# A change to a kernel

A Trainium2 kernel in raw Bass. Each change is traced through the code before it is run; then its result is given, and at the end why.

## The inputs

From the reference program:

~~~python
D_MODEL = 1024
BATCH = 1
SEQ = 1024
DEPTH = 1
DEC_BATCH = 8
DEC_SEQ = 4
PAST_LEN = 256
PAGE_SIZE = 128
H_M = 4
DH_M = 128
W_M = H_M * DH_M
CHUNK = 64
F_BIAS_LO = 3.0
F_BIAS_HI = 6.0
H_D = 4
DQK_D = 64
DV_D = 2 * DQK_D
W_D = H_D * DV_D
Q_BLOCK = 128
D_FF = 2816
CONV_W = 3
EPS = 1e-6
IN_SIZES = (W_M, W_M, W_M, W_M, 2 * H_M, H_D * 2 * DQK_D, H_D * 2 * DQK_D, W_D, D_MODEL, D_MODEL)
D_IN = 4 * W_M + 2 * H_M + 2 * H_D * 2 * DQK_D + W_D + 2 * D_MODEL
kernel_name = 'hybrid_mlstm_diffattn_convffn_step'
~~~

The reference program's inputs, by name, type and shape:

~~~text
x_prompt: float32 [1, 1024, 1024]
x_sample: float32 [8, 4, 1024]
c_prompt: float32 [1, 1024]
c_sample: float32 [8, 1024]
cache_k: float32 [1, 20, 128, 4, 128]
cache_v: float32 [1, 20, 128, 4, 128]
page_table: int32 [8, 2]
state_C: float32 [1, 8, 4, 128, 128]
state_n: float32 [1, 8, 4, 128]
state_m: float32 [1, 8, 4]
state_conv: float32 [1, 8, 2, 2816]
w_ada: float32 [1, 1024, 6144]
b_ada: float32 [1, 6144]
g_pre_mix: float32 [1, 1024]
g_post_mix: float32 [1, 1024]
w_in: float32 [1, 1024, 5640]
b_if: float32 [1, 8]
g_mlstm: float32 [1, 512]
lambda_q1: float32 [1, 64]
lambda_k1: float32 [1, 64]
lambda_q2: float32 [1, 64]
lambda_k2: float32 [1, 64]
g_diff: float32 [1, 512]
w_proj_m: float32 [1, 512, 1024]
w_proj_d: float32 [1, 512, 1024]
w_out: float32 [1, 1024, 1024]
g_pre_ffn: float32 [1, 1024]
g_post_ffn: float32 [1, 1024]
w_up: float32 [1, 1024, 5632]
conv_w: float32 [1, 3, 2816]
conv_b: float32 [1, 2816]
w_down: float32 [1, 2816, 1024]
~~~

## The kernel

This version passes the check below. Parts that the changes do not touch are left out, as marked.

~~~python
import math
from contextlib import ExitStack
import concourse.bass as bass
from concourse import mybir
from concourse.alu_op_type import AluOpType as ALU
ACT = mybir.ActivationFunctionType
F32 = mybir.dt.float32
F32R = mybir.dt.float32r
I32 = mybir.dt.int32
AX_X = mybir.AxisListType.X
P = 128
D_MODEL, SEQ, DEC_B, DEC_T, PAST, PAGE = 1024, 1024, 8, 4, 256, 128
H, DH, DQK, D_FF, CONV_W = 4, 128, 64, 2816, 3
W_MIX = H * DH
D_IN = 4 * W_MIX + 2 * H + 3 * W_MIX + 2 * D_MODEL
EPS = 1e-6
LAM_INIT = 0.8 - 0.6 * math.exp(0.0)
NEG = -1e30
TS = DEC_B * DEC_T
T = SEQ + TS
NTB, TB = 3, T // 3
KT = D_MODEL // P
NCH = SEQ // P
NTT = NCH + 1
FT = D_FF // P
NPG = PAST // PAGE
CW = 2048
NC_ = 256
ADA_CHUNKS = 6 * D_MODEL // NC_
TOK_C = TS + 1
# ... lines 31 to 40 left out
def build(nc, ins, outs):
    I, O = ins, outs
    base = ExitStack()
    cur = [base]
    base.enter_context(nc.allow_non_contiguous_dma(reason="a few columns of 32 to 1024 elements"))
    def sb(name, shape, dt=F32):
        return cur[0].enter_context(nc.sbuf_tensor(name, shape, dt))
    def sem(name):
        return base.enter_context(nc.semaphore(name))
# ... lines 50 to 58 left out
    GATES = scratch("gate_scratch", (2, TOK_C, D_MODEL))
# ... lines 60 to 66 left out
    X1 = scratch("x1_scratch", (T, D_MODEL))
    ps = base.enter_context(nc.psum_tensor("ps", [P, 8, 512], F32))
    w_raw = sb("w_raw", [P, 2, CW])
    w_hi = sb("w_hi", [P, 2, CW], F32R)
    w_lo = sb("w_lo", [P, 2, CW], F32R)
    ident = sb("ident", [P, P])
# ... lines 73 to 80 left out
    minus_half = sb("minus_half", [P, NTT])
# ... lines 82 to 86 left out
    acts_hi = sb("acts_hi", [P, KT, T], F32R)
    acts_lo_at = nc.sbuf_base
    acts_lo = sb("acts_lo", [P, KT, T], F32R)
# ... lines 90 to 92 left out
    tile_done = sem("tile_done")
# ... lines 94 to 104 left out
    def load_chunk(sp, slot, src, kt, split_before=None):
# ... lines 106 to 122 left out
        for n, (k, wi, ai) in enumerate(order):
# ... lines 124 to 181 left out
    def tile_rows(t):
        return P if t < NCH else TS
    def kt2(ap):
        return ap.rearrange("p (b k) n -> p b k n", b=2)
    def of_tokens(which, t):
        A = ada_t[:, which]
        return A[:, :, TS:TS + 1].broadcast_to((P, KT, P)) if t < NCH else A[:, :, 0:TS]
    def transposed_banks(b, r):
        return ps[:, b:b + 2, :].rearrange("p b (k n) -> p b k n", k=4)[:, :, :, 0:r]
    with ExitStack() as scope:
        cur[0] = scope
        XS = 4
        WS = 4
        NCOND = DEC_B + 1
# ... lines 196 to 237 left out
        BA, BT, BG_, A_END = 6, 7, NC_, 16
# ... lines 239 to 761 left out
    with ExitStack() as scope:
        cur[0] = scope
# ... lines 764 to 769 left out
        mix = sb("mix", [P, 2, NCH, DH])
# ... lines 771 to 775 left out
        BS, BO, BT, BZ = 0, 4, 5, 7
# ... lines 777 to 781 left out
        with nc.Block() as block:
# ... lines 783 to 822 left out
            def _(pool):
                retire(pool, early_sems)
                for h in range(H):
                    pool.wait_ge(a_ms, h + 1)
                    pool.tensor_tensor(ssq[:, h % 2, 1, :], ssq[:, h % 2, 0, :], minus_half[:, 0:NCH], ALU.pow).then_inc(o_rstd, 1)
# ... lines 828 to 938 left out
            def _(pe):
# ... lines 940 to 1014 left out
                for q in range(5):
                    tr = pe.transpose(ps[:, BZ, q * 32:(q + 1) * 32], row_in[:, q, :], ident[0:32, 0:32])
# ... lines 1017 to 1052 left out
    NEWC = NPG * PAGE
    NK = NEWC + TS
# ... lines 1055 to 1069 left out
        for n, (k, wi, ai) in enumerate(order):
# ... lines 1071 to 1078 left out
    def gate_weights(sp, t):
        n = behind(t)
        if n is not None and n + 2 < PROJ0 + 2:
            if n + 2 < PROJ0:
                load_chunk(sp, n % 2, w_cols(I["w_in"][0], GATE_COL + (n + 2 - GATE0) * NC_), KT, n + 1)
            else:
                src = (I["w_proj_m"][0], I["w_proj_d"][0])[n % 2].rearrange("(k p) n -> p k n", p=P)
                load_chunk(sp, n % 2, src[:, :, 0:CW // 4], W_MIX // P, n + 1)
    with ExitStack() as scope:
        cur[0] = scope
# ... lines 1089 to 1095 left out
        C = big
# ... lines 1097 to 1130 left out
        with nc.Block() as block:
            @block.sync
            def _(sp):
# ... lines 1134 to 1172 left out
            def _(pool):
                pos.done(pool.memset(at[:], 0.0), "at0")
                pos.done(pool.memset(q_pad[:], 0.0), "q0")
                pos.done(pool.memset(mq_pad[:], 0.0), "mq0")
                dvs.wait(pool, "o_ms")
                pos.done(pool.tensor_tensor(o_s[:, 2:3], o_s[:, 1:2], minus_half[:, 0:1], ALU.pow), "pow_o")
                dvs.wait(pool, "ms")
                pos.done(pool.tensor_tensor(nq[:, 3:4], nq[:, 2:3], minus_half[:, 0:1], ALU.pow), "pow_h")
            @block.scalar
            def _(act):
# ... lines 1183 to 1224 left out
                for m in range(2):
                    acs.done(act.activation(e_s[:, m, :], ps[:, 2 + m, 0:NK], ACT.Exp, bias=sm[:, 2 + m:3 + m], scale=SCALE_D,
                                            accum_out=sm[:, m:m + 1]), f"exp{m}")
# ... lines 1228 to 1244 left out
            def _(dve):
# ... lines 1246 to 1344 left out
            def _(pe):
# ... lines 1346 to 1352 left out
                for n, z in enumerate((Z_DK, Z_DV, Z_MK, Z_MV, Z_MQ)):
                    for h in range(H):
                        tr = pe.matmul(ps[quad(h), n // 4, n % 4 * P:(n % 4 + 1) * P], zs[:, z + h, :], ident[:], start=True, stop=True,
                                       skip_group_check=True)
# ... lines 1357 to 1375 left out
                def k_transposes(b):
# ... lines 1377 to 1379 left out
                    for g in range(NPG):
                        for h in range(H):
                            tr = pe.transpose(ps[:, 4 * (b % 2) + g, h * P:(h + 1) * P], k_pg[:, b % 2, g, h * P:(h + 1) * P], ident[:])
# ... lines 1383 to 1406 left out
                for h in range(H):
                    tr = pe.matmul(ps[quad(h), 1, 0:TS], e_s[quad(h), 0, NEWC:NK], ident[quad(h), quad(h)], start=True, stop=True,
                                   skip_group_check=True)
# ... lines 1410 to 1432 left out
                for b in B8:
# ... lines 1434 to 1438 left out
                    for h in range(H):
                        tr = pe.transpose(ps[:, b % 2, h * P:(h + 1) * P], C[:, b, h, :], ident[:])
# ... lines 1441 to 1489 left out
    M_AT = nc.sbuf_base
# ... lines 1491 to 1495 left out
    with ExitStack() as scope:
        cur[0] = scope
# ... lines 1498 to 1510 left out
        mix = sb("mix_m", [P, 2, H, DH])
# ... lines 1512 to 1515 left out
        BK, BV, BS, BN, BC, BO, BG = 0, 1, 2, 3, 5, 1, 7
# ... lines 1517 to 1528 left out
        with nc.Block() as block:
            @block.sync
            def _(sp):
# ... lines 1532 to 1564 left out
            def _(pool):
                def exponents(c):
                    s = c % LS
                    pool.wait_ge(n_l[s], 80 * (c // LS + 1))
                    npo.done(pool.tensor_tensor(g_bc[:, s], mask_s[:].unsqueeze(1).broadcast_to((P, H, P)), g_bc[:, s], ALU.subtract), ("neg", c))
                    npo.wait(pool, ("neg", c))
                    npo.done(pool.tensor_tensor(g_bc[:, s], g_bc[:, s], over(col(Q_A, c), P), ALU.add), ("nega", c))
                def state_query(c):
                    npo.done(pool.tensor_tensor(i_bc[:, c % LS], i_bc[:, c % LS], mq[:, c % LS], ALU.mult), ("qi", c))
                exponents(0)
                exponents(1)
                state_query(1)
                for c in CH:
                    if c + 1 < NCH:
                        ndv.wait(pool, ("st", c))
                        npo.done(pool.tensor_tensor(c_dec[:], c_st[:, 1 - c % 2], decay_p[:].rearrange("p (h c) -> p h c", h=H)[:, :, c + 1]
                                                    .unsqueeze(2).broadcast_to((P, H, PV1)), ALU.mult), ("cd", c + 1))
                    ndv.wait(pool, ("ms", c))
                    npo.done(pool.tensor_tensor(den[:, c % 2, 3, :], den[:, c % 2, 2, :], minus_half[:, 0:H], ALU.pow), ("pow", c))
                    if c + 2 < NCH:
                        exponents(c + 2)
                        state_query(c + 2)
            @block.scalar
            def _(act):
# ... lines 1589 to 1634 left out
            def _(dve):
# ... lines 1636 to 1700 left out
            def _(pe):
                def prepare(c):
# ... lines 1703 to 1706 left out
                    for h in range(H):
                        tr = pe.transpose(ps[:, BK, h * P:(h + 1) * P], mk[:, s, h], ident[:])
# ... lines 1709 to 1713 left out
                    for h in range(H):
                        tr = pe.transpose(ps[:, BV, h * P:(h + 1) * P], mv[:, s, h], ident[:])
# ... lines 1716 to 1721 left out
                def out_tr(c):
# ... lines 1723 to 1726 left out
                    for h in range(H):
                        tr = pe.transpose(ps[:, BO, h * P:(h + 1) * P], mix[:, c % 2, h], ident[:])
# ... lines 1729 to 1763 left out
                for h in range(H):
                    tr = pe.transpose(ps[:, BK, h * P:(h + 1) * P], c_st[:, NCH % 2, h, 0:DH], ident[:])
# ... lines 1766 to 1787 left out
    def x1_rows(t):
        return X1[t * P:t * P + tile_rows(t), :]
    mg_hi = nc.alloc_sbuf_tensor_at("mg_hi", [P, KT, T], F32R, offset=M_AT)
    mg_lo = nc.alloc_sbuf_tensor_at("mg_lo", [P, KT, T], F32R, offset=BRANCH_AT)
    YS = 3
    xw_hi = nc.alloc_sbuf_tensor_at("w_out_hi", [P, 2, CW], F32R, offset=acts_hi_at)
    xw_lo = nc.alloc_sbuf_tensor_at("w_out_lo", [P, 2, CW], F32R, offset=acts_hi_at + 8 * CW)
    yr = nc.alloc_sbuf_tensor_at("yr_mix", [P, YS, D_MODEL], F32, offset=acts_lo_at)
    xr = nc.alloc_sbuf_tensor_at("xr_mix", [P, 2, D_MODEL], F32, offset=acts_lo_at + 4 * YS * D_MODEL)
    hs = nc.alloc_sbuf_tensor_at("hs", [P, 2, D_MODEL], F32, offset=acts_lo_at + 4 * (YS + 2) * D_MODEL)
    sqr = nc.alloc_sbuf_tensor_at("sqr_mix", [P, D_MODEL], mybir.dt.bfloat16, offset=acts_lo_at + 4 * (YS + 4) * D_MODEL)
    gain_loaded = sem("gain_loaded")
    xr_loaded = [sem("xr_loaded0"), sem("xr_loaded1")]
    yr_ss, yr_v, yr_rstd = sem("yr_ss"), sem("yr_v"), sem("yr_rstd")
    yr_g, yr_x = sem("yr_g"), sem("yr_x")
    yr_stored = [sem(f"yr_stored{s}") for s in range(YS)]
    h_ss, h_v, h_rstd = sem("h_ss"), sem("h_v"), sem("h_rstd")
    h_s, h_tp, h_m = sem("h_scaled"), sem("h_tp"), sem("h_mul")
    h_aff, h_hi, h_lo = sem("h_shifted"), sem("h_hi"), sem("h_lo")
    def first_token(t):
        return t * P if t < NCH else T - P
    def token_rows(t):
        return slice(0, P) if t < NCH else slice(P - TS, P)
    def cols_of(t):
        return slice(t * P, t * P + tile_rows(t))
    with ExitStack() as scope:
        cur[0] = scope
        sb("merged_home", [P, 2 * KT * T])
        h_a = nc.alloc_sbuf_tensor_at("h_a", [P, 2, KT, P], F32, offset=nc.sbuf_base)
        gate = [sb("gate_m", [P, T]), sb("gate_d", [P, T])]
        gain = sb("gain_mix", [P, 2, D_MODEL])
        stats = sb("stats_mix", [P, NTT, 6])
        BH = 6
        def y_banks(t):
            return ps[token_rows(t), 2 * (t % 3):2 * (t % 3) + 2, :]
        def halves(ap):
            return ap.rearrange("p (b n) -> p b n", b=2)
        def stat(t, i):
            return stats[token_rows(t), t, i:i + 1]
        with nc.Block() as block:
            @block.sync
            def _(sp):
# ... lines 1830 to 1839 left out
                for g in range(2):
                    src = (I["w_proj_m"][0], I["w_proj_d"][0])[g].rearrange("(k p) n -> p k n", p=P)
# ... lines 1842 to 1868 left out
            def _(pool):
                def h_shift(t):
                    r = tile_rows(t)
                    pool.wait_ge(h_m, t + 1)
                    pool.tensor_tensor(h_a[:, t % 2, :, 0:r], h_a[:, t % 2, :, 0:r], of_tokens(3, t), ALU.add).then_inc(h_aff, 1)
                for t in range(NTT):
                    half = minus_half[token_rows(t), 0:1]
                    pool.wait_ge(yr_v, t + 1)
                    pool.tensor_tensor(stat(t, 2), stat(t, 1), half, ALU.pow).then_inc(yr_rstd, 1)
                    pool.wait_ge(yr_rstd, t + 1)
                    if t:
                        h_shift(t - 1)
                        pool.wait_ge(h_aff, t)
                    pool.wait_ge(h_v, t + 1)
                    pool.tensor_tensor(stat(t, 5), stat(t, 4), half, ALU.pow).then_inc(h_rstd, 1)
                    pool.wait_ge(h_rstd, t + 1)
                h_shift(NTT - 1)
            @block.scalar
            def _(act):
# ... lines 1888 to 1904 left out
                def y_square(t):
                    act.wait_ge(tile_done, TILE5 + HALF_OF[t, 1])
                    if t:
                        act.wait_ge(h_ss, t)
                    act.activation(halves(sqr[token_rows(t)]), y_banks(t), ACT.Square, accum_out=stat(t, 0)).then_inc(yr_ss, 1)
                def h_square(t):
                    act.wait_ge(yr_x, t + 1)
                    act.wait_ge(yr_ss, t + 1)
                    act.activation(sqr[token_rows(t)], yr[token_rows(t), t % YS, :], ACT.Square, accum_out=stat(t, 3)).then_inc(h_ss, 1)
                def h_scale(t):
                    act.wait_ge(h_rstd, t + 1)
                    if t >= 2:
                        act.wait_ge(h_tp, t - 1)
                    act.activation(hs[token_rows(t), t % 2, :], yr[token_rows(t), t % YS, :], ACT.Copy, scale=stat(t, 5)).then_inc(h_s, 1)
                def h_up(t):
                    act.wait_ge(h_aff, t + 1)
                    act.activation(mg_hi[:, :, cols_of(t)], h_a[:, t % 2, :, 0:tile_rows(t)], ACT.Copy).then_inc(h_hi, 1)
# ... lines 1922 to 1932 left out
            def _(dve):
# ... lines 1934 to 1963 left out
                def y_stat(t):
                    dve.wait_ge(yr_ss, t + 1)
                    dve.tensor_scalar(stat(t, 1), stat(t, 0), 1.0 / D_MODEL, EPS, ALU.mult, ALU.add).then_inc(yr_v, 1)
                def y_out(t):
                    r = token_rows(t)
                    y = yr[r, t % YS, :]
                    dve.wait_ge(yr_rstd, t + 1)
                    if t >= YS:
                        dve.wait_ge(yr_stored[t % YS], 16 * (t // YS))
                        dve.wait_ge(h_s, t - YS + 1)
                    dve.scalar_tensor_tensor(out=halves(y), in0=y_banks(t), scalar=stat(t, 2), in1=halves(gain[r, t // NCH, :]),
                                             op0=ALU.mult, op1=ALU.mult).then_inc(yr_g, 1)
                    dve.wait_ge(xr_loaded[t % 2], 16 * (t // 2 + 1))
                    dve.wait_ge(yr_g, t + 1)
                    dve.tensor_tensor(y, y, xr[r, t % 2, :], ALU.add).then_inc(yr_x, 1)
                def h_stat(t):
                    dve.wait_ge(h_ss, t + 1)
                    dve.tensor_scalar(stat(t, 4), stat(t, 3), 1.0 / D_MODEL, EPS, ALU.mult, ALU.add).then_inc(h_v, 1)
                def h_mul(t):
                    r = tile_rows(t)
                    dve.wait_ge(h_tp, t + 1)
                    if t >= 2:
                        dve.wait_ge(h_lo, t - 1)
                    dve.tensor_tensor(kt2(h_a[:, t % 2, :, 0:r]), transposed_banks(BH, r), kt2(of_tokens(2, t)), ALU.mult).then_inc(h_m, 1)
                def h_low(t):
                    dve.wait_ge(h_hi, t + 1)
                    dve.tensor_tensor(mg_lo[:, :, cols_of(t)], h_a[:, t % 2, :, 0:tile_rows(t)], mg_hi[:, :, cols_of(t)].bitcast(F32),
                                      ALU.subtract).then_inc(h_lo, 1)
# ... lines 1992 to 2005 left out
            def _(pe):
# ... lines 2007 to 2013 left out
                def y_part(t, bank, cols, whi, wlo, ks):
                    c0 = first_token(t)
                    for k in ks:
                        for n, (wi, ai) in enumerate(((0, 0), (1, 0), (0, 1))):
                            w = (whi, wlo)[wi].rearrange("p s (k n) -> p s k n", k=KT)[:, :, k, :]
                            mm = pe.matmul(ps[:, bank, cols].rearrange("p (s n) -> p s n", n=NC_), (mg_hi, mg_lo)[ai][:, k, c0:c0 + P], w,
                                           start=(k == 0 and n == 0), stop=(k == KT - 1 and n == 2), skip_group_check=True)
                    return mm
                def chunk_part(t, c, ks):
                    return y_part(t, 2 * t, slice(c * NC_, (c + 1) * NC_), w_hi[:, c:c + 1, :], w_lo[:, c:c + 1, :], ks)
                def half_tile(t, hf):
                    w = ((w_hi, w_lo), (xw_hi, xw_lo))[hf]
                    y_part(t, 2 * (t % 3) + hf, slice(0, 2 * NC_), w[0][:], w[1][:], range(KT)).then_inc(tile_done, 1)
# ... lines 2027 to 2035 left out
                for t in range(2):
                    chunk_part(t, 1, range(KT)).then_inc(tile_done, 1)
# ... lines 2038 to 2041 left out
                def h_cols(t):
                    r, rows = tile_rows(t), token_rows(t)
                    pe.wait_ge(h_s, t + 1)
                    if t:
                        pe.wait_ge(h_m, t)
                    for k in range(KT):
                        tr = pe.transpose(ps[:, BH + k // 4, k % 4 * P:k % 4 * P + r], hs[rows, t % 2, k * P:(k + 1) * P], ident[rows, rows])
                    tr.then_inc(h_tp, 1)
                for t in range(2, NTT):
                    if t >= 3:
                        pe.wait_ge(yr_g, t - 2)
                    half_tile(t, 0)
                    half_tile(t, 1)
                    if t == 2:
                        h_cols(0)
                    h_cols(t - 1)
                def up_part(j, b):
                    w = [x[:, 0, :].rearrange("p (k n) -> p k n", k=KT) for x in (w_hi, w_lo)]
                    order = products(KT)
                    for n, (k, wi, ai) in enumerate(order):
                        mm = pe.matmul(ps[:, 3 * j + b, 0:TB], w[wi][:, k, j * P:(j + 1) * P], (mg_hi, mg_lo)[ai][:, k, b * TB:(b + 1) * TB],
# ... lines 2063 to 2065 left out
                pe.wait_ge(yr_g, NTT - 2)
                pe.wait_ge(h_lo, 6)
                up_part(0, 0)
                up_part(0, 1)
                h_cols(NTT - 1)
                pe.wait_ge(yr_g, NTT)
                up_part(1, 0)
                up_part(1, 1)
# ... lines 2074 to 2282 stand in the diff
    a_evac = sem("a_evac")
    a_state = sem("a_state")
    a_kept = sem("a_kept")
    f_conv = sem("f_conv")
# ... lines 2287 to 2292 stand in the diff
    with ExitStack() as outer:
        cur[0] = outer
        low = [acts_hi_at]
        def below(name, shape, dt=F32):
            t = nc.alloc_sbuf_tensor_at(name, shape, dt, offset=low[0])
            low[0] += (4 * math.prod(shape[1:]) + 31) // 32 * 32
            assert low[0] <= M_AT
            return t
        f_t = below("f_t", [P, KT, T])
        last_vals = below("last_vals", [P, FT, TAIL * (1 + DEC_B)])
        with ExitStack() as scope:
            cur[0] = scope
            sb("h2_home", [P, 2 * KT * T])
            g_hi = below("g_hi_t", [P, 2, T], F32R)
# ... lines 2307 to 2312 stand in the diff
            def parts(buf, b):
                return [(buf[:, TAIL:TAIL + 2 * TB].rearrange("p (b t) -> p b t", b=2), ps[:, b:b + 2, 0:TB]),
                        (buf[:, TAIL + 2 * TB:TAIL + SEQ], ps[:, b + 2, 0:EDGE]),
# ... lines 2316 to 2324 stand in the diff
                        for q in range(2):
                            i = m + 1 + q
                            n = FFN0 + 3 * m + 3 * q + 2
                            load_chunk(sp, q % 2, up_chunk(i, 0), KT, n - 1)
# ... lines 2329 to 2334 stand in the diff
                        pool.memset(a_ext[j][:, 0:TAIL], 0.0).then_inc(a_state, 1)
                    for k in range(KT):
                        pool.memset(f_t[:, k, :], 0.0).then_inc(f_add, 1)
                    def pair(i, first):
                        for j in range(2):
# ... lines 2340 to 2343 left out
                            pool.tensor_copy(seqs(a_ext[j])[:, :, 0:TAIL],
                                             ff_t[:, bass.ds(f, 1), 0:16].rearrange("p f (b w) -> p (f b) w", b=DEC_B))\
                                .then_inc(a_state, 1)
                        for j in range(2):
                            n = 2 * i + j
                            pool.wait_ge(a_evac, 3 * n + 3)
                            keep = last_vals[:, bass.ds(2 * i + j, 1), :].rearrange("p f n -> p (f n)")
                            pool.tensor_copy(keep[:, 0:TAIL], a_ext[j][:, SEQ:SEQ + TAIL]).then_inc(a_kept, 1)
                            pool.tensor_copy(keep[:, TAIL:].rearrange("p (b w) -> p b w", b=DEC_B),
                                             seqs(a_ext[j])[:, :, DEC_T:DEC_T + TAIL]).then_inc(a_kept, 1)
                    pair(0, True)
# ... lines 2355 to 2360 stand in the diff
                def _(act):
                    def a_tile(i, j, tile, first):
                        act.wait_ge(tile_done, tile)
                        if not first:
                            act.wait_ge(f_conv, 3 * (2 * i + j) - 3)
                            act.wait_ge(a_kept, 2 * (2 * i + j) - 2)
                        for dst, src in parts(a_ext[j], 3 * j):
                            act.activation(dst, src, ACT.Copy).then_inc(a_evac, 1)
                    def gelu(i, j):
                        act.wait_ge(f_conv, 3 * (2 * i + j) + 3)
                        act.activation(conv[j][:, TAIL:AX], conv[j][:, TAIL:AX], ACT.Gelu_apprx_tanh).then_inc(f_gelu, 1)
                    def g_up(i, j, tiles):
                        act.wait_ge(f_mul, 3 * (2 * i + j) + 3)
                        if tiles is not None:
                            act.wait_ge(tile_done, tiles)
                        act.activation(g_hi[:, j, 0:SEQ], conv[j][:, TAIL:TAIL + SEQ], ACT.Copy).then_inc(g_hi_s, 1)
                        act.activation(g_hi[:, j, SEQ:T].rearrange("p (b t) -> p b t", b=DEC_B), seqs(conv[j])[:, :, TAIL:],
                                       ACT.Copy).then_inc(g_hi_s, 1)
# ... lines 2379 to 2385 left out
                    def pair(i, q, loads):
                        t0 = tiles_at(i)
# ... lines 2388 to 2392 left out
                        gelu(i, 1)
                        split_hi(act, (q + 1) % 2, loads[2], t0 + 10)
                        g_up(i, 0, t0 + 10)
                        g_up(i, 1, None)
                    with act.Fori(0, 2 * (NPAIR // 2) - 1, 2) as m:
# ... lines 2398 to 2403 stand in the diff
                        n = 2 * i + j
                        if w == 0:
                            dve.wait_ge(a_evac, 3 * n + 3)
                            dve.wait_ge(a_state, n + 3)
                            if not first:
                                dve.wait_ge(g_hi_s, 4 * i - 2 + 2 * j)
                                dve.wait_ge(g_lo_s, 4 * i - 2 + 2 * j)
                        out = conv[j][:, TAIL:AX]
                        src = a_ext[j][:, w:AX - TAIL + w]
                        f = 2 * i + j
                        if w == 0:
                            ins_ = dve.tensor_scalar(out, src, conv_weight(f, 0), conv_weight(f, CONV_W), ALU.mult, ALU.add)
                        else:
                            dve.wait_ge(f_conv, 3 * n + w)
                            ins_ = dve.scalar_tensor_tensor(out=out, in0=src, scalar=conv_weight(f, w), in1=out,
                                                            op0=ALU.mult, op1=ALU.add)
                        ins_.then_inc(f_conv, 1)
                    def mul_b(i, j, tile):
                        dve.wait_ge(tile_done, tile)
                        dve.wait_ge(f_gelu, 2 * i + j + 1)
                        for dst, src in parts(conv[j], 3 * j):
                            dve.tensor_tensor(dst, dst, src, ALU.mult).then_inc(f_mul, 1)
                    def g_low(i, j):
                        n = 2 * i + j
                        dve.wait_ge(g_hi_s, 2 * n + 1)
                        dve.tensor_tensor(g_lo[:, j, 0:SEQ], conv[j][:, TAIL:TAIL + SEQ], g_hi[:, j, 0:SEQ].bitcast(F32),
                                          ALU.subtract).then_inc(g_lo_s, 1)
                        dve.wait_ge(g_hi_s, 2 * n + 2)
                        dve.tensor_tensor(g_lo[:, j, SEQ:T].rearrange("p (b t) -> p b t", b=DEC_B), seqs(conv[j])[:, :, TAIL:],
                                          g_hi[:, j, SEQ:T].rearrange("p (b t) -> p b t", b=DEC_B).bitcast(F32),
                                          ALU.subtract).then_inc(g_lo_s, 1)
                    def add_down(k, tile, adds):
                        dve.wait_ge(tile_done, tile)
                        dve.wait_ge(f_add, adds)
                        dve.tensor_tensor(by_bank(f_t[:, k, :]), by_bank(f_t[:, k, :]), banks(3 * (k % 2)), ALU.add)\
                            .then_inc(f_add, 1)
# ... lines 2440 to 2448 left out
                    dve.wait_ge(f_add, KT)
                    def pair(i, q, n):
                        t0 = tiles_at(i)
# ... lines 2452 to 2454 left out
                        for k in range(KT):
                            add_down(k, t0 + 3 + k, KT * (i - 1) + k + 1)
# ... lines 2457 to 2459 left out
                                split_lo(dve, q % 2, n + 1)
                        split_lo(dve, (q + 1) % 2, n + 2)
                        for j in range(2):
                            mul_b(i, j, t0 + 11 + j)
                            g_low(i, j)
# ... lines 2465 to 2472 stand in the diff
                        pe.wait_ge(g_lo_s, 4 * i + 4)
                        for k in range(KT):
                            if k < 2:
                                pe.wait_ge(left, counts[k])
                            else:
                                pe.wait_ge(f_add, KT * (i + 1) + k - 1)
                            gemm_tile(pe, slot, 2, D_MODEL, k, g_hi, g_lo, 3 * (k % 2))
                    def pair(i, q, n):
                        pe.wait_ge(w_lo_ready, n + 1)
                        for j in range(2):
                            pe.wait_ge(f_mul, 6 * i - 3 + 3 * j)
                            gemm_tile(pe, q % 2, KT, NC_, j, mg_hi, mg_lo, 3 * j)
                        pe.wait_ge(w_lo_ready, n + 2)
                        down(i - 1, (q + 1) % 2, a_evac, (6 * i + 3, 6 * i + 6))
                        pe.wait_ge(w_lo_ready, n + 3)
                        for j in range(2):
                            pe.wait_ge(f_add, KT * (i + 1) - 1 + j)
                            gemm_tile(pe, q % 2, KT, NC_, j, mg_hi, mg_lo, 3 * j)
                    pe.wait_ge(w_lo_ready, FFN0 + 2)
                    for j in range(2):
                        pe.wait_ge(a_evac, 3 * j + 3)
                        gemm_tile(pe, 1, KT, NC_, j, mg_hi, mg_lo, 3 * j)
# ... lines 2495 to 2503 stand in the diff
    ("k_prompt", (1, 1, SEQ, H, 2 * DQK)), ("v_prompt", (1, 1, SEQ, H, DH)),
    ("C_prompt", (1, 1, H, DH, DH)), ("n_prompt", (1, 1, H, DH)), ("m_prompt", (1, 1, H)),
    ("conv_prompt", (1, 1, CONV_W - 1, D_FF)),
    ("k_sample", (1, DEC_B, DEC_T, H, 2 * DQK)), ("v_sample", (1, DEC_B, DEC_T, H, DH)),
    ("C_sample", (1, DEC_B, H, DH, DH)), ("n_sample", (1, DEC_B, H, DH)), ("m_sample", (1, DEC_B, H)),
    ("conv_sample", (1, DEC_B, CONV_W - 1, D_FF)),
]
def kernel(**inputs):
# ... lines 2512 to 2517 left out
    for name, a in inputs.items():
        a = _np.ascontiguousarray(a)
        arrays[f"in_{name}"] = a
        ins[name] = nc.dram_tensor(f"in_{name}", a.shape, _mybir.dt.from_np(a.dtype), kind="ExternalInput").ap()
    for name, shape in _OUTS:
        outs[name] = nc.dram_tensor(f"out_{name}", shape, F32, kind="ExternalOutput").ap()
    build(nc, ins, outs)
    r = _run(nc, [arrays], core_ids=[0])
    return tuple(r.results[0][f"out_{name}"] for name, _ in _OUTS)
~~~

## The check

Each version is built for the chip and then run in the instruction-level simulator with its race detector on. The run must end, and the outputs must be finite and agree with the reference within bounds. A version can fail by a data race, a semaphore race, a deadlock, NaN or inf, wrong values, a read of memory that it has not written, or a refusal by the build. The simulator fills memory that was never written with NaN and refuses most reads of bytes that still belong to an earlier tile. The race detector takes semaphore waits and drains, with what follows from them, as order. Queue order serves between TensorE's matmuls and transposes, except in the row-tile case below; on another engine it does not order a compute instruction's write after an earlier compute instruction's read, whatever the distance. It also counts as data races, when nothing orders them, two engines on one PSUM bank and 32-partition quadrant, reads included; two matmuls from different row tiles of one tiling mode into one bank and quadrant; and two Pool instructions in which different Q7 cores both read or both write the same 16 partitions, the cores being counted from each operand's start partition. A wait on an engine's compute instruction covers its earlier compute instructions. Most reads of SBUF or PSUM bytes last written under another tensor's name are refused, padding included.

## Change 1, to the kernel above

~~~diff
--- before.py
+++ after.py
@@ -2074,209 +2074,6 @@
                 pe.wait_ge(h_lo, NTT)
                 for j in range(2):
                     up_part(j, 2).then_inc(tile_done, 1)
-    def post_norm(i, y_t, x_src, dst, last_vals=None):
-        nm = ("mix", "ffn")[i]
-        gain_loaded = sem(f"gain_loaded_{nm}")
-        xr_loaded = [sem(f"xr_loaded_{nm}{s}") for s in range(2)]
-        yr_tp = sem(f"yr_tp_{nm}")
-        yr_ss = sem(f"yr_ss_{nm}")
-        yr_v = sem(f"yr_v_{nm}")
-        yr_rstd = sem(f"yr_rstd_{nm}")
-        yr_g = sem(f"yr_g_{nm}")
-        yr_x = sem(f"yr_x_{nm}")
-        yr_stored = [sem(f"yr_stored_{nm}{s}") for s in range(2)]
-        if i == 0:
-            h_ss, h_v, h_rstd = sem("h_ss"), sem("h_v"), sem("h_rstd")
-            h_s, h_tp, h_m = sem("h_scaled"), sem("h_tp"), sem("h_mul")
-            h_aff, h_hi, h_lo = sem("h_shifted"), sem("h_hi"), sem("h_lo")
-        else:
-            lv_tp, lv_rows = sem("lv_tp"), sem("lv_rows")
-        with ExitStack() as scope:
-            cur[0] = scope
-            gain = sb(f"gain_{nm}", [P, 2, D_MODEL])
-            xr = sb(f"xr_{nm}", [P, 2, D_MODEL])
-            YS = 4
-            yr = sb(f"yr_{nm}", [P, YS, D_MODEL])
-            sqr = sb(f"sqr_{nm}", [P, D_MODEL], mybir.dt.bfloat16)
-            stats = sb(f"stats_{nm}", [P, NTT, 6])
-            if i == 0:
-                hs = sb("hs", [P, 2, D_MODEL])
-                h_a = sb("h_a", [P, 2, KT, P])
-            else:
-                lv = sb("last_rows", [18, D_FF])
-            NB = 2 if i == 0 else 4
-            def halves(b, r):
-                return ps[0:r, b:b + 2, :]
-            def rows2(ap, r):
-                return ap[0:r].rearrange("p (b n) -> p b n", b=2)
-            with nc.Block() as block:
-                @block.sync
-                def _(sp):
-                    sp.dma_start(gain[:, 0, :], GATES[i, TS:TS + 1, :].broadcast_to((P, D_MODEL))).then_inc(gain_loaded, 16)
-                    sp.dma_start(gain[0:TS, 1, :], GATES[i, 0:TS, :]).then_inc(gain_loaded, 16)
-                    for t in range(NTT + 1):
-                        if t < NTT:
-                            if t >= 2:
-                                sp.wait_ge(yr_x, t - 1)
-                            sp.dma_start(xr[0:tile_rows(t), t % 2, :], x_src(t)).then_inc(xr_loaded[t % 2], 16)
-                        if t >= 1:
-                            u = t - 1
-                            sp.wait_ge(yr_x, u + 1)
-                            sp.dma_start(dst(u), yr[0:tile_rows(u), u % YS, :]).then_inc(yr_stored[u % 2], 16)
-                    if i == 1:
-                        sp.wait_ge(lv_rows, 2)
-                        sp.dma_start(O["conv_prompt"][0, 0], lv[0:2, :]).then_inc(yr_stored[0], 16)
-                        sp.dma_start(O["conv_sample"][0].rearrange("b w f -> (b w) f"), lv[2:18, :]).then_inc(yr_stored[0], 16)
-                    for s in range(2):
-                        sp.wait_ge(yr_stored[s], 16 * ((NTT + 1 - s) // 2 + (2 if i == 1 and s == 0 else 0)))
-                @block.tensor
-                def _(pe):
-                    def y_rows(t):
-                        r, b = tile_rows(t), 2 * (t % NB)
-                        if t >= NB:
-                            pe.wait_ge(yr_g, t - NB + 1)
-                        if i == 1 and t == 2:
-                            pe.wait_ge(lv_rows, 2)
-                        for k in range(KT):
-                            tr = pe.transpose(ps[0:r, b + k // 4, k % 4 * P:(k % 4 + 1) * P],
-                                              y_t[:, k, t * P:t * P + r], ident[:])
-                        tr.then_inc(yr_tp, 1)
-                    def h_cols(t):
-                        r, b = tile_rows(t), 4 + 2 * (t % 2)
-                        pe.wait_ge(h_s, t + 1)
-                        if t >= 2:
-                            pe.wait_ge(h_m, t - 1)
-                        for k in range(KT):
-                            tr = pe.transpose(ps[:, b + k // 4, k % 4 * P:k % 4 * P + r],
-                                              hs[0:r, t % 2, k * P:(k + 1) * P], ident[0:r, 0:r])
-                        tr.then_inc(h_tp, 1)
-                    if i == 1:
-                        for g in range(2):
-                            if g:
-                                pe.wait_ge(lv_rows, 1)
-                            for f in range(16 * g, min(16 * g + 16, FT)):
-                                tr = pe.transpose(ps[0:18, 4 + f % 16 // 4, f % 4 * P:(f % 4 + 1) * P], last_vals[:, f, :], ident[:])
-                            tr.then_inc(lv_tp, 1)
-                            if g == 0:
-                                y_rows(0)
-                                y_rows(1)
-                    else:
-                        y_rows(0)
-                    for t in range(2 if i == 1 else 1, NTT + 4):
-                        if t < NTT:
-                            y_rows(t)
-                        if i == 0 and t >= 4:
-                            h_cols(t - 4)
-                @block.scalar
-                def _(act):
-                    def y_square(t):
-                        r = tile_rows(t)
-                        act.wait_ge(yr_tp, t + 1)
-                        if t:
-                            act.wait_ge(yr_ss, t)
-                        if i == 0 and t >= 3:
-                            act.wait_ge(h_ss, t - 2)
-                        act.activation(rows2(sqr[:], r), halves(2 * (t % NB), r), ACT.Square,
-                                       accum_out=stats[0:r, t, 0:1]).then_inc(yr_ss, 1)
-                    def h_square(t):
-                        r = tile_rows(t)
-                        act.wait_ge(yr_x, t + 1)
-                        act.wait_ge(yr_ss, min(t + 3, NTT))
-                        if t + 2 >= NTT:
-                            act.wait_ge(h_ss, t)
-                        act.activation(sqr[0:r], yr[0:r, t % YS, :], ACT.Square, accum_out=stats[0:r, t, 3:4]).then_inc(h_ss, 1)
-                    def h_scale(t):
-                        r = tile_rows(t)
-                        act.wait_ge(h_rstd, t + 1)
-                        if t >= 2:
-                            act.wait_ge(h_tp, t - 1)
-                        act.activation(hs[0:r, t % 2, :], yr[0:r, t % YS, :], ACT.Copy, scale=stats[0:r, t, 5:6]).then_inc(h_s, 1)
-                    def h_up(t):
-                        r = tile_rows(t)
-                        act.wait_ge(h_aff, t + 1)
-                        act.activation(acts_hi[:, :, t * P:t * P + r], h_a[:, t % 2, :, 0:r], ACT.Copy).then_inc(h_hi, 1)
-                    def last_rows():
-                        for g, (f0, f1) in enumerate(((0, 16), (16, FT))):
-                            act.wait_ge(lv_tp, g + 1)
-                            for b in range(0, f1 - f0, 4):
-                                m = min(4, f1 - f0 - b)
-                                cp = act.activation(lv[:, (f0 + b) * P:(f0 + b + m) * P], ps[0:18, 4 + b // 4, 0:m * P], ACT.Copy)
-                            cp.then_inc(lv_rows, 1)
-                    for t in range(NTT + 5 if i == 0 else NTT):
-                        if i == 1 and t == 2:
-                            last_rows()
-                        if t < NTT:
-                            y_square(t)
-                        if i == 0 and 0 <= t - 2 < NTT:
-                            h_square(t - 2)
-                        if i == 0 and 0 <= t - 3 < NTT:
-                            h_scale(t - 3)
-                        if i == 0 and 0 <= t - 5 < NTT:
-                            h_up(t - 5)
-                @block.vector
-                def _(dve):
-                    dve.wait_ge(gain_loaded, 32)
-                    def y_stat(t):
-                        r = tile_rows(t)
-                        dve.wait_ge(yr_ss, t + 1)
-                        dve.tensor_scalar(stats[0:r, t, 1:2], stats[0:r, t, 0:1], 1.0 / D_MODEL, EPS, ALU.mult, ALU.add).then_inc(yr_v, 1)
-                    def y_out(t):
-                        r, s = tile_rows(t), t % 2
-                        yt = yr[:, t % YS, :]
-                        dve.wait_ge(yr_rstd, t + 1)
-                        if t >= YS:
-                            dve.wait_ge(yr_stored[s], 16 * (t // 2))
-                            if i == 0:
-                                dve.wait_ge(h_s, t - YS + 1)
-                        dve.scalar_tensor_tensor(out=rows2(yt, r), in0=halves(2 * (t % NB), r), scalar=stats[0:r, t, 2:3],
-                                                 in1=rows2(gain[:, t // NCH, :], r), op0=ALU.mult, op1=ALU.mult).then_inc(yr_g, 1)
-                        dve.wait_ge(xr_loaded[s], 16 * (t // 2 + 1))
-                        dve.wait_ge(yr_g, t + 1)
-                        dve.tensor_tensor(yt[0:r], yt[0:r], xr[0:r, s, :], ALU.add).then_inc(yr_x, 1)
-                    def h_stat(t):
-                        r = tile_rows(t)
-                        dve.wait_ge(h_ss, t + 1)
-                        dve.tensor_scalar(stats[0:r, t, 4:5], stats[0:r, t, 3:4], 1.0 / D_MODEL, EPS, ALU.mult, ALU.add).then_inc(h_v, 1)
-                    def h_mul(t):
-                        r = tile_rows(t)
-                        dve.wait_ge(h_tp, t + 1)
-                        if t >= 2:
-                            dve.wait_ge(h_lo, t - 1)
-                        dve.tensor_tensor(kt2(h_a[:, t % 2, :, 0:r]), transposed_banks(4 + 2 * (t % 2), r),
-                                          kt2(of_tokens(2, t)), ALU.mult).then_inc(h_m, 1)
-                    def h_low(t):
-                        r = tile_rows(t)
-                        dve.wait_ge(h_hi, t + 1)
-                        dve.tensor_tensor(acts_lo[:, :, t * P:t * P + r], h_a[:, t % 2, :, 0:r],
-                                          acts_hi[:, :, t * P:t * P + r].bitcast(F32), ALU.subtract).then_inc(h_lo, 1)
-                    for t in range(NTT + 5 if i == 0 else NTT + 1):
-                        if t < NTT:
-                            y_stat(t)
-                        if i == 0 and 0 <= t - 2 < NTT:
-                            h_stat(t - 2)
-                        if 0 <= t - 1 < NTT:
-                            y_out(t - 1)
-                        if i == 0 and 0 <= t - 4 < NTT:
-                            h_mul(t - 4)
-                        if i == 0 and 0 <= t - 5 < NTT:
-                            h_low(t - 5)
-                @block.gpsimd
-                def _(pool):
-                    def h_shift(t):
-                        r = tile_rows(t)
-                        pool.wait_ge(h_m, t + 1)
-                        pool.tensor_tensor(h_a[:, t % 2, :, 0:r], h_a[:, t % 2, :, 0:r], of_tokens(3, t), ALU.add).then_inc(h_aff, 1)
-                    for t in range(NTT + 4 if i == 0 else NTT):
-                        if t < NTT:
-                            r = tile_rows(t)
-                            pool.wait_ge(yr_v, t + 1)
-                            pool.tensor_tensor(stats[0:r, t, 2:3], stats[0:r, t, 1:2], minus_half[0:r, 0:1], ALU.pow).then_inc(yr_rstd, 1)
-                        if i == 0 and 0 <= t - 2 < NTT:
-                            r = tile_rows(t - 2)
-                            pool.wait_ge(h_v, t - 1)
-                            pool.tensor_tensor(stats[0:r, t - 2, 5:6], stats[0:r, t - 2, 4:5], minus_half[0:r, 0:1], ALU.pow).then_inc(h_rstd, 1)
-                        if i == 0 and 0 <= t - 4 < NTT:
-                            h_shift(t - 4)
     def y_out_rows(t):
         return O["y_prompt"][0, t * P:(t + 1) * P, :] if t < NCH else O["y_sample"].rearrange("b t d -> (b t) d")
     NPAIR = FT // 2
@@ -2287,6 +2084,12 @@
     f_gelu = sem("f_gelu")
     f_mul = sem("f_mul")
     g_hi_s, g_lo_s = sem("g_hi"), sem("g_lo")
+    fg_loaded, lv_tp, lv_rows, lv_stored = sem("fg_loaded"), sem("lv_tp"), sem("lv_rows"), sem("lv_stored")
+    FX = ((0, 1), (1, 4), (4, NCH), (NCH, NTT))
+    fx_loaded = [sem(f"fx_loaded{g}") for g in range(len(FX))]
+    fy_ss, fy_v, fy_rstd, fy_g, fy_x = sem("fy_ss"), sem("fy_v"), sem("fy_rstd"), sem("fy_g"), sem("fy_x")
+    fy_stored = [sem(f"fy_stored{s}") for s in range(4)]
+    FY = len(fy_stored)
     f_add = sem("f_add")
     TAIL = CONV_W - 1
     AX = TAIL + SEQ + DEC_B * (TAIL + DEC_T)
@@ -2307,6 +2110,20 @@
             g_lo = below("g_lo_t", [P, 2, T], F32R)
             a_ext = [below("a_ext0", [P, AX]), sb("a_ext1", [P, AX])]
             conv = [sb(f"conv{j}", [P, AX]) for j in range(2)]
+            f_gain = below("f_gain", [P, 2, D_MODEL])
+            f_stats = sb("f_stats", [P, NTT, 3])
+            fx = nc.alloc_sbuf_tensor_at("fx", [P, NTT, D_MODEL], F32, offset=M_AT)
+            fy = nc.alloc_sbuf_tensor_at("fy", [P, FY, D_MODEL], F32, offset=M_AT + 4 * NTT * D_MODEL)
+            lv = nc.alloc_sbuf_tensor_at("lv", [P, KT * P], F32, offset=M_AT + 4 * (NTT + FY) * D_MODEL)
+            f_sq = nc.alloc_sbuf_tensor_at("f_sq", [P, D_MODEL], mybir.dt.bfloat16, offset=M_AT + 4 * (NTT + FY + 1) * D_MODEL)
+            LV_F = KT
+            LV_N = TAIL * (1 + DEC_B)
+            def f_banks(t):
+                return ps[token_rows(t), 2 * (t % 4):2 * (t % 4) + 2, :]
+            def f_stat(t, i):
+                return f_stats[token_rows(t), t, i:i + 1]
+            def lv_group(q):
+                return slice(32 * q, 32 * q + LV_N), P * min(LV_F, FT - LV_F * q)
             def seqs(ap):
                 return ap[:, TAIL + SEQ:AX].rearrange("p (b w) -> p b w", b=DEC_B)
             EDGE = SEQ - 2 * TB
@@ -2316,9 +2133,12 @@
                         (seqs(buf)[:, :, TAIL:], ps[:, b + 2, EDGE:TB].rearrange("p (b t) -> p b t", b=DEC_B))]
             def tiles_at(i):
                 return TILE6 + 4 + 12 * (i - 1)
+            UP_END = tiles_at(NPAIR - 1) + 12
             with nc.Block() as block:
                 @block.sync
                 def _(sp):
+                    sp.dma_start(f_gain[:, 0, :], GATES[1, TS:TS + 1, :].broadcast_to((P, D_MODEL))).then_inc(fg_loaded, 16)
+                    sp.dma_start(f_gain[P - TS:P, 1, :], GATES[1, 0:TS, :]).then_inc(fg_loaded, 16)
                     def down(i):
                         return I["w_down"][0].rearrange("(k p) n -> p k n", p=P)[:, bass.ds(2 * i, 2), :]
                     with sp.Fori(0, 2 * (NPAIR // 2) - 1, 2) as m:
@@ -2329,6 +2149,22 @@
                             load_chunk(sp, (q + 1) % 2, down(i - 1), 2, n)
                             load_chunk(sp, q % 2, up_chunk(i, 1), KT, n + 1)
                     load_chunk(sp, 0, down(NPAIR - 1), 2, FFN0 + 3 * NPAIR - 2)
+                    sp.wait_ge(tile_done, UP_END)
+                    for g, (a, b) in enumerate(FX):
+                        src = X1[a * P:b * P if b < NTT else T, :].rearrange("(t p) d -> p t d", t=b - a)
+                        sp.dma_start(fx[token_rows(a), a:b, :], src).then_inc(fx_loaded[g], 16)
+                    sp.wait_ge(lv_rows, 3)
+                    for q in range(3):
+                        (r, n), c = lv_group(q), LV_F * P * q
+                        sp.dma_start(O["conv_prompt"][0, 0][:, c:c + n], lv[r.start:r.start + TAIL, 0:n]).then_inc(lv_stored, 16)
+                        sp.dma_start(O["conv_sample"][0].rearrange("b w f -> (b w) f")[:, c:c + n],
+                                     lv[r.start + TAIL:r.stop, 0:n]).then_inc(lv_stored, 16)
+                    for t in range(NTT):
+                        sp.wait_ge(fy_x, t + 1)
+                        sp.dma_start(y_out_rows(t), fy[token_rows(t), t % FY, :]).then_inc(fy_stored[t % FY], 16)
+                    sp.wait_ge(lv_stored, 96)
+                    for s in range(FY):
+                        sp.wait_ge(fy_stored[s], 16 * len(range(s, NTT, FY)))
                 @block.gpsimd
                 def _(pool):
                     for j in range(2):
@@ -2355,6 +2191,9 @@
                     with pool.Fori(0, 2 * (NPAIR // 2) - 1, 2) as m:
                         for q in range(2):
                             pair(m + 1 + q, False)
+                    for t in range(NTT):
+                        pool.wait_ge(fy_v, t + 1)
+                        pool.tensor_tensor(f_stat(t, 2), f_stat(t, 1), minus_half[token_rows(t), 0:1], ALU.pow).then_inc(fy_rstd, 1)
                 def conv_weight(f, j):
                     return ff_t[:, bass.ds(f, 1), 16 + j:17 + j].rearrange("p f n -> p (f n)")
                 @block.scalar
@@ -2398,6 +2237,17 @@
                         for q in range(2):
                             loads = [24 * m + 16 * ((FFN0 + 3 * q + d) // 2 + 1) for d in (3, 4, 5)]
                             pair(m + 1 + q, q, loads)
+                    act.wait_ge(lv_tp, 1)
+                    act.wait_ge(tile_done, UP_END)
+                    for q in range(3):
+                        r, n = lv_group(q)
+                        act.activation(lv[r, 0:n], ps[r, 6:8, :].rearrange("p b n -> p (b n)")[:, 0:n], ACT.Copy).then_inc(lv_rows, 1)
+                    for t in range(NTT):
+                        act.wait_ge(tile_done, UP_END + t + 1)
+                        if t:
+                            act.wait_ge(fy_ss, t)
+                        act.activation(f_sq[token_rows(t)].rearrange("p (b n) -> p b n", b=2), f_banks(t), ACT.Square,
+                                       accum_out=f_stat(t, 0)).then_inc(fy_ss, 1)
                 @block.vector
                 def _(dve):
                     def conv_op(i, j, w, first=False):
@@ -2465,8 +2315,27 @@
                     with dve.Fori(0, 2 * (NPAIR // 2) - 1, 2) as m:
                         for q in range(2):
                             pair(m + 1 + q, q, FFN0 + 3 * m + 3 * q + 4)
-                    for k in range(KT):
-                        add_down(k, tiles_at(NPAIR) + k + 1, KT * (NPAIR - 1) + k + 1)
+                    dve.wait_ge(fg_loaded, 32)
+                    def y_stat(t):
+                        dve.wait_ge(fy_ss, t + 1)
+                        dve.tensor_scalar(f_stat(t, 1), f_stat(t, 0), 1.0 / D_MODEL, EPS, ALU.mult, ALU.add).then_inc(fy_v, 1)
+                    def y_out(t):
+                        r = token_rows(t)
+                        y = fy[r, t % FY, :]
+                        dve.wait_ge(fy_rstd, t + 1)
+                        if t >= FY:
+                            dve.wait_ge(fy_stored[t % FY], 16 * (t // FY))
+                        dve.scalar_tensor_tensor(out=y.rearrange("p (b n) -> p b n", b=2), in0=f_banks(t), scalar=f_stat(t, 2),
+                                                 in1=f_gain[r, t // NCH, :].rearrange("p (b n) -> p b n", b=2),
+                                                 op0=ALU.mult, op1=ALU.mult).then_inc(fy_g, 1)
+                        for g, (a, b) in enumerate(FX):
+                            if t == a:
+                                dve.wait_ge(fx_loaded[g], 16)
+                        dve.wait_ge(fy_g, t + 1)
+                        dve.tensor_tensor(y, y, fx[r, t, :], ALU.add).then_inc(fy_x, 1)
+                    for t in range(NTT):
+                        y_stat(t)
+                        y_out(t)
                 @block.tensor
                 def _(pe):
                     def down(i, slot, left, counts):
@@ -2495,9 +2364,46 @@
                     with pe.Fori(0, 2 * (NPAIR // 2) - 1, 2) as m:
                         for q in range(2):
                             pair(m + 1 + q, q, FFN0 + 3 * m + 3 * q + 2)
+                    pe.wait_ge(a_kept, 2 * FT)
+                    for c in range(LV_F):
+                        for q in range(3):
+                            f = LV_F * q + c
+                            if f < FT:
+                                mm = pe.matmul(ps[lv_group(q)[0], 6 + c // 4, c % 4 * P:c % 4 * P + P], last_vals[:, f, :], ident[:],
+                                               start=True, stop=True, skip_group_check=True)
+                    mm.then_inc(lv_tp, 1)
+                    def rows_so_far(t):
+                        c0 = first_token(t)
+                        for k in range(KT):
+                            pe.matmul(ps[:, 2 * (t % 4) + k // 4, k % 4 * P:k % 4 * P + P], f_t[:, k, c0:c0 + P], ident[:],
+                                      start=(k % 4 == 0), stop=False, skip_group_check=True)
+                    def last_down(t):
+                        c0 = first_token(t)
+                        w = [x[:, 0, :].rearrange("p (k n) -> p k n", k=2) for x in (w_hi, w_lo)]
+                        for k in range(2):
+                            for n, (wi, ai) in enumerate(((0, 0), (1, 0), (0, 1))):
+                                for hf in range(2):
+                                    mm = pe.matmul(ps[:, 2 * (t % 4) + hf, :], (g_hi, g_lo)[ai][:, k, c0:c0 + P],
+                                                   w[wi][:, k, hf * 512:hf * 512 + 512],
+                                                   start=False, stop=(k == 1 and n == 2), skip_group_check=True)
+                        mm.then_inc(tile_done, 1)
+                    pe.wait_ge(f_add, KT * NPAIR)
+                    pe.wait_ge(f_mul, 6 * NPAIR - 3)
+                    rows_so_far(0)
+                    pe.wait_ge(f_mul, 6 * NPAIR)
+                    rows_so_far(1)
+                    rows_so_far(2)
                     pe.wait_ge(w_lo_ready, FFN0 + 3 * NPAIR)
-                    down(NPAIR - 1, 0, f_mul, (6 * NPAIR - 3, 6 * NPAIR))
-        post_norm(1, f_t, x1_rows, y_out_rows, last_vals)
+                    pe.wait_ge(g_lo_s, 4 * NPAIR)
+                    for t in range(NTT):
+                        last_down(t)
+                        u = t + 3
+                        if u < NTT:
+                            if u == 3:
+                                pe.wait_ge(lv_rows, 3)
+                            else:
+                                pe.wait_ge(fy_g, u - 3)
+                            rows_so_far(u)
     base.close()
 _OUTS = [
     ("y_prompt", (1, SEQ, D_MODEL)), ("y_sample", (DEC_B, DEC_T, D_MODEL)),
~~~

### Trace

1. Hunks.
- H1 removes `post_norm`, with its Block, its semaphores and the barrier between it and the FFN block.
- H2 adds semaphores `fg_loaded`, `lv_*`, `fx_loaded[4]`, `fy_*`, `fy_stored[4]`; FY=4.
- H3 adds `f_gain` (below), `f_stats`, and `fx`, `fy`, `lv`, `f_sq` at M_AT, over `mg_hi` and `h2_home`; `f_banks(t)` is banks 2(t%4), +1; LV_N=18.
- H4 adds `UP_END` and the gain loads.
- H5: SP loads `fx`, stores `lv` and `fy`.
- H6: Pool `pow` loop on `f_stats`.
- H7: ACT copies banks 6:8 to `lv`, squares into `f_sq`.
- H8: DVE drops the last `add_down` pass, adds `y_stat`, `y_out`.
- H9: PE transposes `last_vals` by matmul, adds `rows_so_far`, `last_down`.

2. Counts. FT=22, NPAIR=11. Fori m=0,2,..,8 gives i=1..10. PE `pair(i)` makes 2+8+2=12 tiles, matching `add_down` at t0+3+k and `mul_b` at t0+11+j. UP_END=tiles_at(10)+12 is the last up tile. `last_down(t)` makes UP_END+t+1, the value ACT waits for. f_add: 8 memsets + 80 = 88 = KT*NPAIR. f_mul ends at 66, g_lo_s at 44, a_kept at 44 = 2*FT. All waits are reachable.

3. Space at M_AT. One `mg` tensor is 8*1056*4 = 33792 B; `h2_home` is 67584 B. fx 36864, fy 16384, lv 4096, f_sq 2048: 59392 B, inside 67584. Below: f_t 33792, last_vals 1584→1600, g_hi and g_lo 8448 each, a_ext0 1074*4=4296→4320, f_gain 8192: 64800 B. `acts_hi` plus `acts_lo` span 67584 B before M_AT, so `assert low[0] <= M_AT` holds by at least 2784 B.

4. Does a new write over `mg_hi`/`mg_lo` overtake their last PE read? The last reader is `gemm_tile(..., mg_hi, mg_lo)` of pair 10, ending at UP_END. SP has `sp.wait_ge(tile_done, UP_END)` before `fx`; ACT has `act.wait_ge(tile_done, UP_END)` before `lv`, and `f_sq` follows; `fy` is written after `fy_rstd`, which follows UP_END+t+1. Each read range is written under the new name first: fx rows 96:128 of slot 8, lv[r,0:n], fy[r]. Closed by those waits.

5. X1 was stored in an earlier Block, as were GATES. FX group 3: rows 1024:1056, t=1, into fx[96:128, 8:9]; shapes (32,1,1024). Group 1: rows 128:512, 3 tiles. Each group has its own semaphore, waited at 16 at t=0,1,4,8.

6. lv matmuls. lhsT [128,18], output partitions 0:18, 32:50, 64:82, column tiles at 0, 32, 64, same row tile. q=2: f=16+c<22, c≤5, n=768: bank 6 and 256 columns of bank 7, exactly the ACT read. Each has start=True and nothing accumulates. The last `mm` is c=7,q=1, last issued; matmuls complete in order per the Trainium skill, "TensorE: Matmul & The Clock Gate". Banks 6-7 are unused in the FFN loop (banks 0-5). The next write, `rows_so_far(3)`, waits `lv_rows` 3. ACT's reads of 6:8 overlap PE only on banks 0-5. Ordered.

7. lv stores: `lv[r.start:r.start+2]` prompt, next 16 rows sample, matching `keep[:, 0:TAIL]` then (b w). Six DMAs, 96. Right layout.

8. PSUM accumulation. `rows_so_far`: start at k=0 and k=4 clears the bits of each whole bank on all four quadrants; k=1..3 without start overwrite and set bits, per the Trainium skill, "PSUM — Partial Sum Buffer". `last_down` then adds over all 512 columns. No other start touches that bank between: u=t+3 uses (t+3)%4. For t=8, c0=928, tokens 1024..1055 land on partitions 96:128 = `token_rows(8)`. Weight view k=2, n=1024 matches `down`. Sum correct.

9. Bank reuse. rows_so_far(0) on banks 0,1 waits f_mul 63, closing `mul_b(10,0)` on banks 0-2. rows 1 and 2 (banks 2-5) wait 66. rows_so_far(u), u≥4, reuses tile u-4's banks; `fy_g >= u-3` is y_out(u-4), whose wait chain passes through ACT's square. For u=8: fy_g 5, tile 4, banks 0,1. DVE and ACT on one bank: y_out(t) follows fy_ss t+1 through fy_v and fy_rstd. f_t reads follow f_add 88. g_hi: g_lo_s 44 follows g_hi_s 44. No deadlock: fy_g(u-3) needs last_down(u-4)=last_down(t-1), issued already.

10. ACT neighbours: `f_sq` rewrites wait `fy_ss, t`. DVE: fy slot reuse waits `fy_stored[t%4]` 16*(t//4); one DMA in flight per slot, since the next store waits fy_x t+1. Final counts 48,32,32,32. In `y_out(8)` inputs fy, fx, f_gain, scalar all start at 96. y_stat(t+1) touches a different column.

11. Pool neighbours. The check counts two Pool instructions in which different Q7 cores read the same 16 partitions, cores counted from each operand's start. pow(7) reads `minus_half[0:128, 0:1]`: core 6 reads 96-111. pow(8) reads `minus_half[96:128, 0:1]`, start 96: core 0 reads 96-111. Is pow(8) ordered after pow(7)? The new loop lacks the `pool.wait_ge(yr_rstd, t + 1)` found in the mix block, and the removed code used rows 0:r. The only wait is `pool.wait_ge(fy_v, 9)`. fy_v 9 comes from y_stat(8). In DVE's order y_stat(8) follows y_out(7), which opens with `dve.wait_ge(fy_rstd, 8)`, the completion of pow(7). A wait holds later instructions on that queue, so y_stat(8) issues after pow(7) finished, and pow(8) follows from it. The interleaving `y_stat(t); y_out(t)` closes it transitively.

12. pow(8) against earlier Pool work: `tensor_copy` instructions precede pow(7), and a wait on an instruction covers earlier ones. pow(0) starts at partition 0 like the copies, on other tensors.

13. The `f_gain` load at block start lies in the former `acts_lo` region, holding `yr`, `xr`, `hs`, `sqr` from the mix block. Offset 56608-64800 from acts_hi_at is acts_lo+22816..31008: hs (20480-28672) and sqr. That Block has ended; `f_t` and `g_hi` writes rest on the same Block end. DVE waits `fg_loaded` 32 and reads slot 1 only on 96:128, the rows written.

14. Semaphores. lv_rows 3 waited whole by SP and PE. tile_done waits after the loop are constants on one incrementing engine. fy_stored waits meet only one increment set. Removed waits: of the waits of `down(10)`, those on w_lo_ready, g_lo_s and f_mul are kept; its f_add waits for k = 2 to 7 went with the last `add_down` pass. New semaphores are 17, those removed with `post_norm(1)` 13; the total is not printed. The weight load and split for `down(10)` sit partly in omitted lines and are unchanged.

15. Legality. fp32 matmuls with `ident` and column-tiled output of 18 partitions; f32r matmuls with start=False accumulate onto fp32 sums with N=512, one bank. DVE takes one PSUM input. Pool touches SBUF only. lv copies start at 0, 32, 64 with 18 partitions.

16. Forecast. No certain fault appears. The riskiest access is pow(8) on partitions 96:128, closed by `dve.wait_ge(fy_rstd, t + 1)` before y_stat(8); next are the writes over `mg_hi`, closed by the UP_END waits. Residual risk lies in omitted lines and the space assert. The version should pass.

Verdict before the run: it passes the check (chance of passing: 77 in 100).

### Result

The version passed the check. It also gave the right result on a Trainium2 chip.

## Why change 1 passed

A near version failed with a semaphore race:

~~~text
SemaphoreRace: DVE (I-11634) waits for semaphore $251 fx_loaded0 >= 16, which can be met by SP (I-10747) (incremented it to 16) and also by SP (I-10755) (incremented it to 80): on hardware the wait may pass after either.
~~~

From that version to this one:

~~~diff
--- before.py
+++ after.py
@@ -2086,5 +2086,6 @@
     g_hi_s, g_lo_s = sem("g_hi"), sem("g_lo")
     fg_loaded, lv_tp, lv_rows, lv_stored = sem("fg_loaded"), sem("lv_tp"), sem("lv_rows"), sem("lv_stored")
-    fx_loaded = [sem(f"fx_loaded{t}") for t in range(2)]
+    FX = ((0, 1), (1, 4), (4, NCH), (NCH, NTT))
+    fx_loaded = [sem(f"fx_loaded{g}") for g in range(len(FX))]
     fy_ss, fy_v, fy_rstd, fy_g, fy_x = sem("fy_ss"), sem("fy_v"), sem("fy_rstd"), sem("fy_g"), sem("fy_x")
     fy_stored = [sem(f"fy_stored{s}") for s in range(4)]
@@ -2150,6 +2151,7 @@
                     load_chunk(sp, 0, down(NPAIR - 1), 2, FFN0 + 3 * NPAIR - 2)
                     sp.wait_ge(tile_done, UP_END)
-                    for t in range(NTT):
-                        sp.dma_start(fx[token_rows(t), t, :], x1_rows(t)).then_inc(fx_loaded[t % 2], 16)
+                    for g, (a, b) in enumerate(FX):
+                        src = X1[a * P:b * P if b < NTT else T, :].rearrange("(t p) d -> p t d", t=b - a)
+                        sp.dma_start(fx[token_rows(a), a:b, :], src).then_inc(fx_loaded[g], 16)
                     sp.wait_ge(lv_rows, 3)
                     for q in range(3):
@@ -2327,5 +2329,7 @@
                                                  in1=f_gain[r, t // NCH, :].rearrange("p (b n) -> p b n", b=2),
                                                  op0=ALU.mult, op1=ALU.mult).then_inc(fy_g, 1)
-                        dve.wait_ge(fx_loaded[t % 2], 16 * (t // 2 + 1))
+                        for g, (a, b) in enumerate(FX):
+                            if t == a:
+                                dve.wait_ge(fx_loaded[g], 16)
                         dve.wait_ge(fy_g, t + 1)
                         dve.tensor_tensor(y, y, fx[r, t, :], ALU.add).then_inc(fy_x, 1)
@@ -2372,5 +2376,6 @@
                         c0 = first_token(t)
                         for k in range(KT):
-                            pe.transpose(ps[:, 2 * (t % 4) + k // 4, k % 4 * P:k % 4 * P + P], f_t[:, k, c0:c0 + P], ident[:])
+                            pe.matmul(ps[:, 2 * (t % 4) + k // 4, k % 4 * P:k % 4 * P + P], f_t[:, k, c0:c0 + P], ident[:],
+                                      start=(k % 4 == 0), stop=False, skip_group_check=True)
                     def last_down(t):
                         c0 = first_token(t)
~~~

The change moves the residual loads into the FFN block and issues them all at once after `sp.wait_ge(tile_done, UP_END)`, with no wait between them. The code gives each of the four `FX` groups one DMA and its own semaphore, and `dve.wait_ge(fx_loaded[g], 16)` at t = 0, 1, 4, 8 can be met by that DMA alone.

The near version used `fx_loaded[t % 2]` for nine loads. Tiles 0, 2, 4, 6, 8 put five DMAs in flight on `fx_loaded0`, 5 × 16 = 80. The message names DVE's wait `fx_loaded0 >= 16` (I-11634), met by I-10747 (to 16) or I-10755 (to 80), likely the loads of tiles 0 and 8.

The rule comes from the Trainium skill, "DMA: Bandwidth & Descriptors": DMAs in flight on one semaphore do not complete in order, a later one's increments can fill the count, and stale data was seen on trn2 this way. The message agrees. The removed `post_norm` used the same `16 * (t // 2 + 1)` count safely, because `sp.wait_ge(yr_x, t - 1)` held load t until tile t-2 of that slot was consumed, leaving one DMA in flight per semaphore.

The trace in hindsight. Step 5 decided it: each `FX` group has its own semaphore and a single DMA, the very point on which the near version failed. Step 11's chain through `dve.wait_ge(fy_rstd, t + 1)` and step 4's `UP_END` waits hold, and the race detector's silence agrees. Steps resting on left-out lines: 2 (`TILE6`, `gemm_tile` incrementing `tile_done`), 3 (that `acts_hi` and `acts_lo` end at or below `M_AT`), 5 (the `X1` and `GATES` stores), 13 (the Block end as order) and 14 (the split for the last `down` chunk, the semaphore total). The build and run settle the space assert and the semaphore total; the chip result supports step 8's accumulation.

To carry over. When a change turns paced, slot-by-slot loads into a burst issued with no wait between them, count the DMAs in flight on each semaphore: a wait below the full total is sound only if each increment it does not count is ordered after the wait or after the increments it counts.
